# A change to a kernel

A Trainium2 kernel in raw Bass. Each change is traced through the code before it is run; then its result is given, and at the end why.

## The inputs

From the reference program:

~~~python
D_MODEL = 1024
BATCH = 1
SEQ = 256
DEPTH = 2
DEC_BATCH = 8
DEC_SEQ = 1
PAST_LEN = 256
PAGE_SIZE = 128
D_POOL = D_MODEL // 2
POOL_WINDOWS = (2, 4, 8, 16)
POOL_GROUP = D_POOL // len(POOL_WINDOWS)
POOL_HIST = max(POOL_WINDOWS) - 1
D_CONV = D_MODEL // 2
CONV_WIDTH = 3
HEAD_DIM = 64
N_HEADS = D_MODEL // HEAD_DIM
N_KV = 4
GROUP = N_HEADS // N_KV
D_ATTN = N_HEADS * HEAD_DIM
D_KV = N_KV * HEAD_DIM
ROT_DIM = HEAD_DIM // 4
ROPE_THETA = 500000.0
CMP_LEN = 32
CMP_STRIDE = 16
SEL_LEN = 64
N_SEL = 8
WINDOW = 512
Q_BLOCK = 64
FORCE_SCORE = 1.0e4
LN_EPS = 1e-5
ALPHA = (2 * DEPTH) ** 0.25
BETA = (8 * DEPTH) ** -0.25
IN_SIZES = (D_POOL, D_POOL,
            D_CONV, D_CONV, D_CONV, D_CONV,
            D_ATTN, D_KV, D_KV, D_KV, D_KV, D_KV, D_KV, 3 * N_HEADS, D_ATTN,
            3 * D_MODEL)
D_IN = sum(IN_SIZES)
kernel_name = 'nsa_pool_conv_gated_hybrid_step'
~~~

The reference program's inputs, by name, type and shape:

~~~text
x_prompt: float32 [1, 256, 1024]
x_sample: float32 [8, 1, 1024]
cache_k_cmp: float32 [2, 20, 128, 4, 64]
cache_v_cmp: float32 [2, 20, 128, 4, 64]
cache_k_sel: float32 [2, 20, 128, 4, 64]
cache_v_sel: float32 [2, 20, 128, 4, 64]
page_table: int32 [8, 2]
state_k_win: float32 [2, 8, 256, 4, 64]
state_v_win: float32 [2, 8, 256, 4, 64]
state_pool: float32 [2, 8, 15, 512]
state_conv: float32 [2, 8, 2, 512]
w_in: float32 [2, 1024, 9776]
pool_w: float32 [2, 4, 128, 128]
pool_scale: float32 [2, 512]
conv_w: float32 [2, 3, 512]
cmp_pe: float32 [2, 2, 32, 64]
cmp_w: float32 [2, 2, 2048, 64]
proj_a: float32 [2, 512, 1024]
proj_b: float32 [2, 512, 1024]
proj_c: float32 [2, 1024, 1024]
w_out: float32 [2, 1024, 1024]
ln_g: float32 [2, 1024]
ln_b: float32 [2, 1024]
~~~

## The kernel

This version passes the check below. Parts that the changes do not touch are left out, as marked.

~~~python
from contextlib import ExitStack
import numpy as np
import concourse.bass as bass
from concourse import mybir
F32 = mybir.dt.float32
F32R = mybir.dt.float32r
BF16 = mybir.dt.bfloat16
I32 = mybir.dt.int32
ALU = mybir.AluOpType
ACT = mybir.ActivationFunctionType
AX_X = mybir.AxisListType.X
P = 128
DEPTH = 2
D_MODEL = 1024
SEQ = 256
NB = 8
T = SEQ + NB
PAST = 256
KEYS = PAST + 1
HD = 64
HEADS = 16
PAIRS = HEADS // 2
GP = 2
R = 4
CT = 16
TAPS = 32
CMP_CACHED = NB * 2 * 4 * P // 2
CMP_OWN = 2 * 4 * SEQ // 2
NC = 15
KT8 = D_MODEL // P
ALPHA = (2 * DEPTH) ** 0.25
EPS = 1e-5
QK = HD ** -0.5
MASKED = -1.0e30
FLOOR = -1.0e29
WINDOWS = (2, 4, 8, 16)
HIST = 15
KC, VC, KS, KW, VS, VW, Q, NG = 0, 2, 4, 6, 8, 10, 12, 20
PU, CB, CC, CX, PZ, CZ, AZ = 21, 25, 29, 33, 37, 41, 45
KEPT = 53
LATE = 38
Y_A_HI, Y_B_HI, Y_C_HI, M_HI = VS, CZ, KC, AZ
LATE_PV = 46
ROPED = [KS, KS + 1, KW, KW + 1] + list(range(Q, Q + 8))
ROPE_PAIRS = [KS, KW] + list(range(Q, Q + 8, 2))
RING = 5
K_HI, Q_HI = 2, 6
WARM = 11
PRM = {}
# ... lines 50 to 54 left out
N_PRM = _at
CST = {}
# ... lines 57 to 63 left out
N_CST = _at
ST_PP, ST_PS, ST_CP, ST_CS, N_ST = 0, 60, 540, 548, 612
FIRST_TILES = [*range(KC, VS), *range(Q, NG + 1), *range(VS, Q), *range(NG + 1, 25)]
COMPRESS_STEPS = (
    {16: [("cmp_k", 0)], 18: [("cmp_sum", 0), ("cmp_v", 0)], 19: [("cmp_rope", 0)], 21: [("cmp_sum", 1)]},
    {13: [("cmp_k", 0)], 14: [("cmp_v", 0)], 16: [("cmp_sum", 0)], 18: [("cmp_sum", 1)], 19: [("cmp_rope", 0)]})
AFTER_PLACE = {
# ... lines 71 to 74 left out
AFTER_OUT = {1: [("shift", 0)], 3: [("square", 0), ("square", 1)], 4: [("square", 2), ("square", 3)],
             5: [("square", 4)], 6: [("square", 5)]}
def make_order(l):
    order = []
# ... lines 79 to 84 left out
    for p in range(PAIRS):
# ... lines 86 to 88 left out
        for g2 in range(2):
# ... lines 90 to 109 left out
            if u in POOL_AFTER:
                order.append(("pool", POOL_AFTER.index(u)))
    order += [("turn", HEADS - 2), ("one_cmp_scores", 0), ("one_scores", 0), ("dense", 41), ("turn", HEADS - 1),
              ("dense", 42), ("pv", PAIRS - 1), ("pv_out", PAIRS - 1), ("one_turn", 0), ("conv", 0), ("dense", 43), ("one_pv", 0), ("conv", 1),
              ("dense", 44), ("conv", 2), ("dense", 45), ("one_scores", 1), ("dense", 46), ("one_turn", 1),
# ... lines 115 to 117 left out
              ("dense", 52), ("y_high", 1), ("y_rest", 0), ("y_high", 2)]
    for n in range(3 * GATE_RING):
        order.append(("gate", n))
        order += [[("y_rest", 1), ("y_rest", 2), ("y", 3)], [("y_high", 3)], [("y_rest", 3), ("y", 4)],
                  [("y_high", 4)], [("y_rest", 4), ("y", 5)], [("y_high", 5)], [("y_rest", 5)], [], []][n]
    for i in range(KT8):
        if i >= GATE_RING:
            order += [("gate", 3 * i + j) for j in range(3)]
        order.append(("merge", i))
    for i in range(KT8):
        order += [("out", i)] + AFTER_OUT.get(i, [])
    if l == DEPTH - 1:
        return order + [("mean", 0), ("square", 6), ("square", 7), ("norm", 0)]
    order += [("pre_k", 0), ("pre_k", 1), ("pre_k", 2), ("mean", 0), ("pre_k", 3), ("square", 6), ("square", 7)]
    order += [("pre_k", t) for t in range(4, KT8)] + [("pre_v", t) for t in range(KT8)]
    return order + [("norm", 0)]
POOL_AFTER = (2, 3, 4, 6, 7, 9, 10, 12)
CMP_PV_AFTER = (3, 5)
GATE_RING = 3
COPIES = 4
SHIFT_AT = 2
Y_PARTS = [(CB, Y_B_HI, 4), (PU, Y_A_HI, 4)] + [(Q + 2 * n, Y_C_HI + 2 * n, 2) for n in range(4)]
ORDERS = [make_order(l) for l in range(DEPTH)]
STEPS = [(l, step, i) for l in range(DEPTH) for step, i in ORDERS[l]]
_silu = [s for s in ORDERS[0] if s[0] == "silu" or s[0] == "dense" and s[1] >= AZ]
SIGMOIDS, SIGMOIDS_BEFORE = len(_silu), {s: n + 1 for n, s in enumerate(_silu)}
SLOTS_OF_STEP = {"dense": 1, "cmp_k": 1, "cmp_v": 1, "gate": 1, "merge": 2, "out": 1, "pre_k": 1, "pre_v": 1}
COMPRESS = ("cmp_k", "cmp_v", "pre_k", "pre_v")
SLOT_OF, SLOTS, SPLIT_SLOTS = {}, 0, []
for _l, _step, _i in STEPS:
    if _step in SLOTS_OF_STEP and not (_step in ("pre_k", "pre_v") and _i):
        SLOT_OF[_l, _step, _i] = SLOTS
        if _step not in COMPRESS:
            SPLIT_SLOTS += range(SLOTS, SLOTS + SLOTS_OF_STEP[_step])
        SLOTS += SLOTS_OF_STEP[_step]
SPLIT_NO = {n: d for d, n in enumerate(SPLIT_SLOTS)}
SPLITS = len(SPLIT_SLOTS)
HI_RING = 3
D0, D1, SA, SB, PT0, PT1, OT, MI = range(8)
def banks_of(l, step, i):
    if step in ("pre_k", "pre_v"):
        return [] if i else [(PT0, PT1)[step == "pre_v"]]
    if l and step in ("cmp_k", "cmp_v"):
# ... lines 161 to 165 left out
    if step == "merge":
        return [SA, SB, PT0] if i % 2 == 0 else [PT1, OT, MI]
    if step == "out":
        return [(KEPT + 3 * KT8 + i) % 2]
    if step in ("turn", "cmp_pv"):
        return [PT0, PT1]
    if step == "scores":
        return [SA, SB, MI]
    if step == "pv":
        return [OT]
    if step == "mix":
        return [(SA, SB, PT0, PT1)[i]]
    if step == "v_rows":
        return [(PT0, PT1)[i]]
    if step == "one_scores":
        return [(SA, PT0)[i]]
    if step == "one_turn":
        return [(PT1, SB)[i]]
    if step == "one_pv":
        return [OT] if i else []
    return {"v_new": [OT], "cmp_k": [SA, SB], "gates": [MI],
            "cmp_v": [OT, PT0], "cmp_rope": [MI],
            "cmp_vrows": [SB], "cmp_scores": [SA], "cmp_back": [PT1], "cmp_turn": [PT0], "one_cmp_scores": [SB],
            "one_cmp_turn": [MI], "one_out": [MI]}.get(step, [])
def plan_fills():
    fill, total = {}, [0] * 8
    for l, step, i in STEPS:
        for j, b in enumerate(banks_of(l, step, i)):
            total[b] += 1
            fill[l, step, i, j] = (b, total[b])
    return fill
FILL = plan_fills()
BY_SLOT = set(SLOTS_OF_STEP)
def filled_count(l, step, i, j):
    bank, k = FILL[l, step, i, j]
    return bank, sum(1 for (_, s, _, _), (b, m) in FILL.items() if b == bank and m <= k and s not in BY_SLOT)
def plan_splits():
    split = {}
    for l, step, i in STEPS:
        if (l, step, i) in SLOT_OF and step not in COMPRESS:
            used = [SPLIT_NO[SLOT_OF[l, step, i] + j] for j in range(SLOTS_OF_STEP[step])]
            split[l, step, i] = [d + 2 for d in used if d + 2 < SPLITS]
    for l in range(DEPTH):
        for p in range(PAIRS):
            split[l, "scores", p] = split.pop((l, "dense", 25 + 2 * p))
        for n, tile in enumerate(FIRST_TILES):
            for step, i in COMPRESS_STEPS[l].get(n, []):
                if step in ("cmp_k", "cmp_v"):
                    split[l, step, i] = split.pop((l, "dense", FIRST_TILES[n + 1]))
        split[l, "norm", 0] = split[l, "out", KT8 - 1]
        split[l, "out", KT8 - 1], split[l, "out", KT8 - 2] = split[l, "out", KT8 - 2], []
    return split
SPLIT_AT = plan_splits()
SWAP_AFTER = {SLOT_OF[l, "dense", n + 1] + 1: (l, n) for l in range(DEPTH) for n in [KC, VC] + ROPE_PAIRS}
PARAMS_AT = {SLOT_OF[l, "dense", RING]: l for l in range(DEPTH)}
CROSS_AFTER = {SLOT_OF[l, step, 0] + l: (l, n) for l in range(DEPTH) for n, step in enumerate(("cmp_k", "cmp_v"))}
ROPE_Z = [0, 2, 0, 2, 4, 6]
VECTOR_STEPS = 100
def trunk(nc, x_in, weights, params, consts, pages, kcmp, vcmp, ksel, vsel, kwin, vwin,
          y_out, kv_out, state_out, kwin_out, vwin_out):
    n_pool = kcmp.shape[1]
    with ExitStack() as ctx:
        def sb(name, shape, dt=F32):
            return ctx.enter_context(nc.sbuf_tensor(name, shape, dt))
        def sem(name):
            return ctx.enter_context(nc.semaphore(name))
        bank = [ctx.enter_context(nc.psum_tensor(f"bank{b}", [P, 512], F32)) for b in range(8)]
        def shared(name, shape, at, dt=F32R):
            return nc.alloc_sbuf_tensor_at(name, shape, dt, offset=at)
        x_hi = sb("x_hi", [P, KT8, T], F32R)
# ... lines 236 to 245 left out
        ring_at = nc.sbuf_base
        ring = sb("ring", [P, RING, KT8, P])
        w_lo = shared("w_lo", [P, RING, KT8, P], ring_at)
        w_hi = sb("w_hi", [P, HI_RING, KT8, P], F32R)
        cache_a = sb("cache_a", [P, 10 * GP * PAST])
        cache_b = sb("cache_b", [P, 10 * GP * PAST])
        prm = sb("prm", [P, N_PRM])
        cst = sb("cst", [P, N_CST])
        page = sb("page", [1, NB * 2], I32)
        causal_b = sb("causal_b", [P, P], BF16)
        ident_b = sb("ident_b", [P, P], BF16)
        ones = sb("ones", [P, P])
        eps = sb("eps", [P, 1])
        v_rows = sb("v_rows", [P, 2, 4 * P])
        v_new_c = sb("v_new_c", [P, GP, 2, NB])
        v_new = sb("v_new", [2 * NB, GP * P])
        gate = sb("gate", [P, 99])
        gate_d = sb("gate_d", [P, NB, HEADS])
        kc_all = sb("kc_all", [P, GP, NB + 1, CT])
        vc_all = sb("vc_all", [P, GP, NB + 1, CT])
        vc_rep = sb("vc_rep", [P, GP, 8, CT])
        kc_bd = sb("kc_bd", [P, GP, 2, CT])
        vc_one = sb("vc_one", [P, GP, P])
        bias = sb("bias", [P, 2])
        tmp = sb("tmp", [P, 3, 288])
# ... lines 271 to 288 left out
        rstd = sb("rstd", [P, T])
        z_shift, z_sum, mean_sq = tmp[:, 0, 0:T], tmp[:, 1, 0:T], tmp[:, 2, 0:T]
        NE = HIST + SEQ
# ... lines 292 to 321 left out
        def c(name):
            at, n = CST[name]
            return cst[:, at:at + n]
        def pr(name, i=0, n=None):
            at, size = PRM[name]
            return prm[:, at + i:at + i + (size if n is None else n)]
        ident, perm = c("ident"), c("perm")
# ... lines 329 to 339 left out
        output_ready, last_ready, centered = sem("output_ready"), sem("last_ready"), sem("centered")
        scaled, residual = sem("scaled"), sem("residual")
# ... lines 342 to 362 left out
        k_new_ready = sem("k_new_ready")
        one_max_ready, one_exped, one_probs = sem("one_max_ready"), sem("one_exped"), sem("one_probs")
        sel_v_used = sem("sel_v_used")
        sigmoids = sem("sigmoids")
        pooled, convolved = sem("pooled"), sem("convolved")
        y_ready = sem("y_ready")
        y_hi_ready, y_split = sem("y_hi_ready"), sem("y_split")
        m_hi_ready, m_split = sem("m_hi_ready"), sem("m_split")
        merged, squared, std_ready = sem("merged"), sem("squared"), sem("std_ready")
        mean_ready, squared_sum = sem("mean_ready"), sem("squared_sum")
        shift_sum, shift_ready, shifted = sem("shift_sum"), sem("shift_ready"), sem("shifted")
        z_summed, squares_summed = sem("z_summed"), sem("squares_summed")
        mean_squared, var_ready = sem("mean_squared"), sem("var_ready")
        state_ready, state_staged = sem("state_ready"), sem("state_staged")
        pool_goes = sem("pool_goes")
        k_stored, v_stored, state_stored, win_copied, y_stored = (
            sem("k_stored"), sem("v_stored"), sem("state_stored"), sem("win_copied"), sem("y_stored"))
        block = ctx.enter_context(nc.Block())
        def wait_slot(eng, l, step, i, j=None):
            s = SLOT_OF[l, step, i] + (SLOTS_OF_STEP[step] - 1 if j is None else j)
            eng.wait_ge(slots_done, RING + s + 1)
        def wait_filled(eng, l, step, i, j=0):
            b, k = filled_count(l, step, i, j)
            eng.wait_ge(filled[b], k)
        def wait_emptied(eng, l, step, i, j=0):
            b, k = FILL[l, step, i, j]
            eng.wait_ge(emptied[b], k)
        @block.sync
        def _(sp):
            def load(row, i):
                return sp.dma_start(ring[:, i % RING, :, :], weights[row].rearrange("a p (k n) -> (a p) k n", k=KT8)
                                    ).then_inc(landed[i % RING], 16)
            def swap(l, first):
                for n in (first, first + 1):
                    wait_emptied(sp, l, "dense", n)
                if first in ROPE_PAIRS:
                    u = ROPE_PAIRS.index(first)
                    if u == 0:
                        sp.wait_ge(z_clear, 1)
                    if 2 <= u < 4:
                        sp.wait_ge(roped, l * len(ROPED) + 2 * (u - 1))
                    if u >= 4:
                        sp.wait_ge(cmp_swapped, 2 * l + u - 3)
                    dst = ROPE_Z[u]
                    for at in (0, 8, HD, HD + 8):
# ... lines 408 to 410 left out
                else:
                    if first == KC:
                        sp.wait_ge(z_clear, 1)
                    dst = 4 if first == KC else 6
                    for at in (0, HD):
                        sp.dma_start(z[HD - at:2 * HD - at, dst:dst + 2, 0:SEQ], h[at:at + HD, first:first + 2, 0:SEQ]
                                     ).then_inc(own_landed[first // VC], 16)
            def cross(l, which):
                for j in range(1 if l else 2):
                    wait_emptied(sp, l, ("cmp_k", "cmp_v")[which], 0, j)
                if l:
                    wait_emptied(sp, l - 1, ("pre_k", "pre_v")[which], 0)
                for at in (0, HD):
                    sp.dma_start(other[HD - at:2 * HD - at, which], halves[at:at + HD, which]
                                 ).then_inc(other_landed[which], 16)
            load(slice(0, 1), 0)
            for k in range(KT8 // 2):
                part = slice(2 * k, 2 * k + 2)
                sp.dma_start(m[:, part, :], x_in[:, part, :]).then_inc(x_loaded[k], 16)
            load(slice(1, 2), 1)
            for n in range(2, SLOTS):
                before = n - RING
                if before >= 0:
                    sp.wait_ge(slots_done, RING + before + 1)
                load(slice(n, n + 1), n)
                if before in SWAP_AFTER:
                    swap(*SWAP_AFTER[before])
                if before in CROSS_AFTER:
                    cross(*CROSS_AFTER[before])
                if n in PARAMS_AT:
                    l = PARAMS_AT[n]
                    sp.wait_ge(x_ready, (l + 1) * (KT8 // 2))
                    sp.dma_start(prm[:, :], params[l]).then_inc(params_loaded, 16)
            for k in range(KT8 // 2):
                part = slice(2 * k, 2 * k + 2)
                if k < KT8 // 2 - 1:
                    sp.wait_ge(output_ready, k + 1)
                else:
                    sp.wait_ge(last_ready, 1)
                sp.dma_start(y_out[:, part, :], m[:, part, :]).then_inc(y_stored, 16)
            sp.wait_ge(y_stored, KT8 // 2 * 16)
        @block.gpsimd
        def _(pool):
            pool.dma_start(page[:, :], pages).then_inc(pages_loaded, 16)
            pool.memset(ones[:, :], 1.0 / D_MODEL).then_inc(ones_ready, 1)
            pool.memset(eps[:, :], EPS)
            pool.memset(zf, 0.0).then_inc(z_clear, 1)
            for which in range(2):
                pool.memset(own_rows[which][:, :, 1, :], 0.0)
            for t in (kc_all, vc_all, kc_bd):
                dims = " ".join("abcd"[:len(t.shape) - 1])
                pool.memset(t[tuple(slice(None) for _ in t.shape)].rearrange(f"p {dims} -> p ({dims})"), 0.0)
            pool.memset(p_cmp[:, :], 0.0)
            pool.wait_ge(landed[RING - 1], 16)
            pool.dma_start(cst[:, :], consts).then_inc(consts_loaded, 16)
            pool.wait_ge(consts_loaded, 16)
            pool.tensor_copy(causal_b[:, :], c("causal"))
            pool.tensor_copy(ident_b[:, :], ident).then_inc(tables_ready, 1)
            pool.wait_ge(pages_loaded, 16)
            def load_pages(l, cache, dst_of, landed_sem):
                with pool.Fori(0, NB) as b:
                    for half in range(2):
                        pg = pool.value_load(page[0:1, bass.ds(b * 2 + half, 1)], min_val=0, max_val=n_pool - 1)
                        pool.dma_start(dst_of(b, half), cache[bass.ds(l, 1), bass.ds(pg, 1)].rearrange(
                            "a b p n -> (a b p) n" if len(cache.shape) == 4 else "a b p g n -> (a b p) g n")
                            ).then_inc(landed_sem, 16)
            def cmp_dst(view):
                return lambda b, half: view[:, bass.ds(b * 2 + half, 1), :].rearrange("p s t -> p (s t)")
            def go():
                pool.sem_inc(pool_goes, 1)
            for l in range(DEPTH):
                if l == 0:
                    pool.wait_ge(x_ready, KT8 // 2)
                    go()
                    load_pages(l, kcmp, cmp_dst(cmp_view[0]), cmp_k_landed)
                    load_pages(l, vcmp, cmp_dst(cmp_view[1]), cmp_v_landed)
# ... lines 487 to 490 left out
                pool.wait_ge(max_ready, l * HEADS + 2)
                wait_slot(pool, l, "cmp_k", 0)
                go()
                load_pages(l, ksel, lambda b, half: k_one[:, bass.ds(b, 1), :, half * P:half * P + P].rearrange(
# ... lines 495 to 549 left out
                if l + 1 < DEPTH:
                    wait_filled(pool, l, "one_scores", 1)
                    wait_emptied(pool, l, "merge", 0)
                    go()
                    load_pages(l + 1, kcmp, cmp_dst(cmp_view[0]), cmp_k_landed)
                    wait_filled(pool, l, "one_pv", 1)
                    go()
                    load_pages(l + 1, vcmp, cmp_dst(cmp_view[1]), cmp_v_landed)
                for i in range(1, KT8 - 1):
                    if i == 1:
                        pool.wait_ge(shifted, l + 1)
                    else:
                        wait_emptied(pool, l, "out", i)
                    go()
                    pool.tensor_tensor(z_sum, z_sum if i > 1 else z[:, 0, :], z[:, i, :], ALU.add).then_inc(z_summed, 1)
                    pool.wait_ge(squared, l * KT8 + i + 1)
                    go()
                    pool.tensor_tensor(h[:, 0, :], h[:, 0, :], h[:, i, :], ALU.add).then_inc(squares_summed, 1)
                    pool.wait_ge(z_summed, l * (KT8 - 2) + i)
                    pool.wait_ge(squares_summed, l * (KT8 - 2) + i)
            pool.wait_ge(win_copied, 2 * COPIES * DEPTH * 16)
            pool.wait_ge(k_stored, DEPTH * 16)
            pool.wait_ge(v_stored, DEPTH * 16)
            pool.wait_ge(state_stored, DEPTH * 16)
        @block.tensor
        def _(pe):
            pe.sem_inc(slots_done, RING)
            def keep_warm(times, columns):
                for n in range(times):
                    pe.matmul(bank[OT][:, 0:columns], ones[:, :], c("rope_c")[:, 0:columns] if columns > P else ones[:, :],
                              start=True, stop=True)
            pe.wait_ge(ones_ready, 1)
            keep_warm(WARM, P)
            for l in range(DEPTH):
                def weight(i):
                    s = i % RING
                    pe.wait_ge(landed[s], (i // RING + 1) * 16)
                    return ring[:, s]
                def split_weight_at(i):
                    d = SPLIT_NO[i]
                    pe.wait_ge(w_lo_ready, d + 1)
                    return w_hi[:, d % HI_RING], w_lo[:, i % RING]
                def out_bank(step, i, j=0):
                    b, k = FILL[l, step, i, j]
                    if k > 1:
                        pe.wait_ge(emptied[b], k - 1)
                    return bank[b]
                def done(ins, step, i, j=0):
                    b, _ = FILL[l, step, i, j]
                    ins.then_inc(filled[b], 1)
                def product(out, w, rhs, k0=0, kn=KT8, ready=None):
                    w_high, w_rest = w
                    for k in range(kn):
                        if ready:
                            ready(k)
                        high, rest = rhs(k)
                        pe.matmul(out, w_high[:, k0 + k, :], high, start=(k == 0), stop=False)
                        pe.matmul(out, w_rest[:, k0 + k, :], high, start=False, stop=False)
                        ins = pe.matmul(out, w_high[:, k0 + k, :], rest, start=False, stop=(k == kn - 1))
                    return ins
                def own_scores(out, n, keys):
                    for q in range(2):
                        for gp in range(GP):
                            for b4 in range(4):
                                b = 4 * q + b4
                                ins = pe.matmul(out[32 * b4:32 * b4 + 32, 0:n], q_pad[:, b, gp, :], keys(b, gp),
                                                start=(q == 0 and gp == 0), stop=(q == 1 and gp == 1),
                                                skip_group_check=True)
                    return ins
                def cached_tap(out, w, which, tap):
                    return pe.matmul(out[:, 0:CMP_CACHED // KT8].rearrange("p (n m) -> p n m", m=32), w[:, tap, :],
                                     tap_view[which][:, tap], start=(tap == 0), stop=(tap == KT8 - 1))
                def x_tile(k):
                    return x_hi[:, k, :], x_lo[:, k, :]
                for step, i in ORDERS[l]:
# ... lines 625 to 749 left out
                        def factors(rows, part):
                            q_high, k_high = z_r[rows, Q_HI + i % 2, :], z_r[rows, K_HI:K_HI + 4, :]
                            q_rest, k_rest = h_r[rows, tile, :], h_r[rows, KS:KS + 4, :]
                            return ((q_high, k_high), (q_rest, k_high), (q_high, k_rest))[part]
                        def late_scores(g2, br, part):
                            q_of, k_of = factors(slice(g2 * HD, g2 * HD + HD), part)
                            pe.matmul(late[g2][:, br * 2 * P:(br + 1) * 2 * P], q_of[:, P:2 * P],
                                      k_of[:, 2 * br + gp, 0:2 * P], start=(br == 0 and part == 0), stop=False,
                                      skip_group_check=True)
                        def early_scores(g2, part):
                            q_of, k_of = factors(slice(g2 * HD, g2 * HD + HD), part)
                            return pe.matmul(early[:, g2 * 2 * P:(g2 + 1) * 2 * P].rearrange("p (a n) -> p a n", a=2),
                                             q_of[:, 0:P], k_of[:, gp:gp + 3:2, 0:P],
                                             start=(g2 == 1 and part == 0), stop=False, skip_group_check=True)
                        def masked(bank_, parts, j):
                            done(pe.matmul(parts, ident_b[:, :],
                                           causal_b[:, :].unsqueeze(1).to_broadcast([P, parts.shape[1], P]),
                                           start=False, stop=True, skip_group_check=True), step, i, j)
# ... lines 768 to 904 left out
                    elif step == "out":
                        def merge_tile(k):
                            return h_r[:, M_HI + k, :], m_lo[:, k, :]
                        def shift_at(k):
                            if k == SHIFT_AT:
                                wait_emptied(pe, l, "out", 0)
                                pe.matmul(bank[SA][:, 0:T], ones[:, :], z[:, 0, :], start=True, stop=True
                                          ).then_inc(shift_sum, 1)
# ... lines 913 to 916 left out
                        elif i == 0:
                            outs = [out_bank(step, n)[:, 0:T] for n in range(2)]
                            ws = []
                            for ks in (range(0, KT8 - 1), range(KT8 - 1, KT8)):
                                for n in range(2):
                                    if n == len(ws):
                                        ws.append(split_weight_at(SLOT_OF[l, step, n]))
                                    for k in ks:
# ... lines 925 to 927 left out
                                        w_high, w_rest = ws[n]
                                        pe.matmul(outs[n], w_high[:, k, :], high, start=(k == 0), stop=False)
                                        pe.matmul(outs[n], w_rest[:, k, :], high, start=False, stop=False)
                                        ins = pe.matmul(outs[n], w_high[:, k, :], rest, start=False,
                                                        stop=(k == KT8 - 1))
                                    if k == KT8 - 1:
                                        ins.then_inc(slots_done, 1)
                    elif step == "square":
                        if i == KT8 - 2:
                            pe.wait_ge(squares_summed, (l + 1) * (KT8 - 2))
                            pe.matmul(bank[SB][:, 0:T], ones[:, :], h[:, 0, :], start=True, stop=False)
                        elif i == KT8 - 1:
                            pe.wait_ge(squared, (l + 1) * KT8)
                            pe.matmul(bank[SB][:, 0:T], ones[:, :], h[:, i, :], start=False, stop=True
                                      ).then_inc(squared_sum, 1)
                    elif step == "mean":
                        pe.wait_ge(shift_ready, l + 1)
                        pe.wait_ge(z_summed, l * (KT8 - 2) + KT8 - 2)
                        pe.matmul(bank[SA][:, 0:T], ones[:, :], z_sum, start=True, stop=False)
                        wait_emptied(pe, l, "out", KT8 - 1)
                        pe.matmul(bank[SA][:, 0:T], ones[:, :], z[:, KT8 - 1, :], start=False, stop=True
                                  ).then_inc(mean_ready, 1)
        @block.scalar
        def _(act):
            def round_weight(slot, d):
                act.activation(w_hi[:, d % HI_RING], ring[:, slot % RING], ACT.Copy).then_inc(w_hi_ready, 1)
            act.wait_ge(landed[0], 16)
            round_weight(0, 0)
            for k in range(KT8 // 2):
                act.wait_ge(x_loaded[k], 16)
                act.activation(x_hi[:, 2 * k:2 * k + 2, :], m[:, 2 * k:2 * k + 2, :], ACT.Copy
                               ).then_inc(x_hi_ready, 1)
            act.wait_ge(landed[1], 16)
            round_weight(1, 1)
            for l in range(DEPTH):
                def emptied_by(ins, step, i, j=0):
                    ins.then_inc(emptied[FILL[l, step, i, j][0]], 1)
                def cached_out(layer, step, which):
                    b = FILL[layer, step, 0, 0][0]
                    src = bank[b][:, :].rearrange("p (b t g n) -> p t b g n", b=NB, t=2, g=4)
                    for t in range(2):
                        ins = act.activation(halves[:, which, 0:NB, :, 8 * t:8 * t + 8], src[:, t], ACT.Copy)
                    ins.then_inc(emptied[b], 1)
                def round_next(step, i, which=None):
                    for n, d in enumerate(SPLIT_AT.get((l, step, i), [])):
                        if which is not None and n != which:
                            continue
                        slot = SPLIT_SLOTS[d]
                        act.wait_ge(landed[slot % RING], (slot // RING + 1) * 16)
                        if d >= HI_RING:
                            act.wait_ge(slots_done, RING + SPLIT_SLOTS[d - HI_RING] + 1)
                        round_weight(slot, d)
                for step, i in ORDERS[l]:
                    if step != "norm":
                        round_next(step, i)
                    if step == "dense":
# ... lines 984 to 989 left out
                        if i >= AZ:
                            act.activation(h[:, i, :], src, ACT.Sigmoid).then_inc(sigmoids, 1)
                        else:
                            if i == NG:
# ... lines 994 to 1071 left out
                    elif step == "one_cmp_scores":
                        act.wait_ge(one_max_ready, 3 * l + 1)
                        act.activation(p_cmp[:, 0:NC], bank[SB][:, 0:NC], ACT.Exp, bias=one_max[:, 2:3],
                                       accum_out=one_sum[:, 2:3]).then_inc(emptied[SB], 1)
                    elif step == "one_scores":
                        act.wait_ge(one_max_ready, 3 * l + 2 + i)
# ... lines 1078 to 1100 left out
                    elif step == "gate":
# ... lines 1102 to 1104 left out
                        wait_slot(act, l, step, i)
                        emptied_by(act.activation(g[:, tile % GATE_RING, j, :], bank[FILL[l, step, i, 0][0]][:, 0:T],
                                                  ACT.Sigmoid), step, i)
                    elif step == "merge":
                        act.wait_ge(merged, l * KT8 + i + 1)
                        act.activation(h_r[:, M_HI + i, :], m[:, i, :], ACT.Copy).then_inc(m_hi_ready, 1)
                    elif step == "shift":
                        act.wait_ge(shift_sum, l + 1)
                        act.activation(z_shift, bank[SA][:, 0:T], ACT.Copy, scale=float(KT8)).then_inc(shift_ready, 1)
                        act.activation(rstd[:, 0:1], eps[:, :], ACT.Sqrt)
                    elif step == "square":
                        if i < 2:
                            act.wait_ge(shifted, l + 1)
                        else:
                            wait_emptied(act, l, "out", i)
                        act.activation(h[:, i, :], z[:, i, :], ACT.Square).then_inc(squared, 1)
                    elif step == "norm":
                        act.wait_ge(mean_ready, l + 1)
                        act.activation(mean_sq, bank[SA][:, 0:T], ACT.Square).then_inc(mean_squared, 1)
                        act.wait_ge(var_ready, l + 1)
                        act.activation(rstd[:, :], rstd[:, :], ACT.Sqrt, bias=eps[:, :]).then_inc(std_ready, 1)
                        round_next(step, i)
                        for n in range(KT8 - 2 if l == DEPTH - 1 else KT8):
                            if n % 2 == 0:
                                act.wait_ge(scaled, l * 4 + n // 2 + 1)
                            if l == DEPTH - 1:
                                ins = act.activation(m[:, n, :], z[:, n, :], ACT.Identity, bias=pr("ln_b", n, 1),
                                                     scale=pr("ln_g", n, 1))
                            else:
                                ins = act.activation(x_hi[:, n, :], z[:, n, :], ACT.Identity, bias=pr("ln_b", n, 1))
                            if n % 2:
                                ins.then_inc(output_ready if l == DEPTH - 1 else x_hi_ready, 1)
        @block.vector
        def _(dve):
            def rest_of_weight(slot, d):
                dve.tensor_tensor(w_lo[:, slot % RING], ring[:, slot % RING], w_hi[:, d % HI_RING].bitcast(F32),
                                  ALU.subtract).then_inc(w_lo_ready, 1)
            def rest_of_input(k):
                dve.tensor_tensor(x_lo[:, 2 * k:2 * k + 2, :], m[:, 2 * k:2 * k + 2, :],
                                  x_hi[:, 2 * k:2 * k + 2, :].bitcast(F32), ALU.subtract).then_inc(x_ready, 1)
            dve.wait_ge(w_hi_ready, 1)
            rest_of_weight(0, 0)
            for k in range(KT8 // 2):
# ... lines 1148 to 1151 left out
            for l in range(DEPTH):
                steps = [0]
                def link(ins):
                    steps[0] += 1
                    ins.then_inc(vector_step, 1)
                    dve.wait_ge(vector_step, l * VECTOR_STEPS + steps[0])
                def emptied_by(ins, step, i, j=0):
                    ins.then_inc(emptied[FILL[l, step, i, j][0]], 1)
                    wait_emptied(dve, l, step, i, j)
                def rest_next(step, i, which=None):
                    for n, d in enumerate(SPLIT_AT.get((l, step, i), [])):
                        if which is not None and n != which:
                            continue
                        dve.wait_ge(w_hi_ready, d + 1)
                        rest_of_weight(SPLIT_SLOTS[d], d)
                for step, i in ORDERS[l]:
# ... lines 1168 to 1272 left out
                    elif step == "cmp_back":
# ... lines 1274 to 1285 left out
                        dve.tensor_tensor(cs[:, :, :], cs[:, :, :], c_max[:, :].unsqueeze(2).to_broadcast([P, 32, CT]),
                                          ALU.subtract).then_inc(cmp_shifted, 1)
                        dve.wait_ge(cmp_shifted, l + 1)
                    elif step == "k_split":
                        dve.wait_ge(k_stored, (l + 1) * 16)
                        dve.wait_ge(k_hi_ready, l + 1)
                        dve.tensor_tensor(h_r[:, KS:KS + 4, 0:SEQ], h[:, KS:KS + 4, 0:SEQ],
                                          z_r[:, K_HI:K_HI + 4, 0:SEQ].bitcast(F32), ALU.subtract).then_inc(k_split, 1)
                    elif step == "q_split":
                        dve.wait_ge(q_hi_ready, l * PAIRS + i + 1)
                        dve.tensor_tensor(h_r[:, Q + i, 0:SEQ], h[:, Q + i, 0:SEQ],
                                          z_r[:, Q_HI + i % 2, 0:SEQ].bitcast(F32), ALU.subtract).then_inc(q_split, 1)
                    elif step == "cmp_sums":
                        dve.wait_ge(cmp_exped, l + 1)
                        link(dve.tensor_reduce(c_sum[:, :], cs[:, :, :], AX_X, ALU.add))
                        link(dve.tensor_scalar(c_sum[:, :], c_sum[:, :], 1e-30, None, ALU.max))
                        link(dve.reciprocal(c_sum[:, :], c_sum[:, :]))
                        wait_emptied(dve, l, "gates", 0)
                        link(dve.tensor_tensor(c_sum[:, :].rearrange("p (q n) -> p q n", q=2),
                                               c_sum[:, :].rearrange("p (q n) -> p q n", q=2),
# ... lines 1306 to 1309 left out
                    elif step == "scores":
# ... lines 1311 to 1314 left out
                        dve.tensor_reduce(u_max[:, :, 2:4], bank[MI][:, :].rearrange("p (g a n) -> p g a n", g=2, a=2),
                                          AX_X, ALU.max, negate=True).then_inc(max_ready, 1)
                        wait_filled(dve, l, step, i, 1)
                        dve.tensor_reduce(u_max[:, 1, 0:2], bank[SB][:, :].rearrange("p (a n) -> p a n", a=2),
                                          AX_X, ALU.max, negate=True).then_inc(max_ready, 1)
                        dve.wait_ge(max_ready, l * HEADS + 2 * i + 2)
                    elif step == "exp":
                        if i % 2 == 0:
                            rest_next("scores", i // 2)
                    elif step == "scale":
                        if i == HEADS // 2:
                            wait_slot(dve, l, "cmp_k", 0)
                            dve.tensor_copy(k_one[:, :, :, PAST], h[:, KS:KS + 2, SEQ:T].rearrange("p g b -> p b g")
                                            ).then_inc(k_new_ready, 1)
# ... lines 1329 to 1484 left out
                    elif step == "y_rest":
                        lo, hi, tiles = Y_PARTS[i]
                        dve.wait_ge(y_hi_ready, len(Y_PARTS) * l + i + 1)
                        dve.tensor_tensor(h_r[:, lo:lo + tiles, :], h[:, lo:lo + tiles, :],
                                          h_r[:, hi:hi + tiles, :].bitcast(F32), ALU.subtract).then_inc(y_split, 1)
                    elif step == "merge":
                        rest_next(step, i, 0)
# ... lines 1492 to 1517 left out
                    elif step == "out":
                        if i == 2:
                            dve.wait_ge(shift_ready, l + 1)
                            dve.tensor_tensor(z[:, 0:2, :], z[:, 0:2, :], z_shift.unsqueeze(1).to_broadcast([P, 2, T]),
                                              ALU.subtract).then_inc(shifted, 1)
                            dve.wait_ge(shifted, l + 1)
                        psum = bank[FILL[l, step, i, 0][0]][:, 0:T]
# ... lines 1525 to 1533 left out
                    elif step == "norm":
                        def center(first, n):
                            part = z[:, first:first + n, :]
                            dve.tensor_tensor(part, part, bank[SA][:, 0:T].unsqueeze(1).to_broadcast([P, n, T]),
                                              ALU.subtract).then_inc(centered, 1)
                        if l == DEPTH - 1:
                            dve.wait_ge(mean_squared, l + 1)
                            center(0, 2)
                        dve.wait_ge(mean_squared, l + 1)
                        dve.wait_ge(squared_sum, l + 1)
                        dve.tensor_tensor(rstd[:, :], bank[SB][:, 0:T], mean_sq, ALU.subtract).then_inc(var_ready, 1)
                        dve.wait_ge(var_ready, l + 1)
                        if l == DEPTH - 1:
                            center(2, 2)
                        else:
                            center(0, 4)
                        dve.wait_ge(centered, 2 * l + (2 if l == DEPTH - 1 else 1))
                        dve.wait_ge(std_ready, l + 1)
                        link(dve.reciprocal(rstd[:, :], rstd[:, :]))
                        dve.wait_ge(state_stored, (l + 1) * 16)
                        for k in range(4):
                            if k == 2:
                                center(4, 4)
                                dve.wait_ge(centered, 2 * l + (3 if l == DEPTH - 1 else 2))
                            if l == DEPTH - 1:
                                part = z[:, 2 * k:2 * k + 2, :]
                                dve.tensor_tensor(part, part, rstd[:, :].unsqueeze(1).to_broadcast([P, 2, T]), ALU.mult
                                                  ).then_inc(scaled, 1)
                                continue
                            for n in (2 * k, 2 * k + 1):
                                ins = dve.scalar_tensor_tensor(out=z[:, n, :], in0=z[:, n, :],
                                                               scalar=pr("ln_g", n, 1), in1=rstd[:, :],
                                                               op0=ALU.mult, op1=ALU.mult)
                            ins.then_inc(scaled, 1)
                        if l == DEPTH - 1:
                            dve.wait_ge(scaled, (l + 1) * 4)
                            for n in (KT8 - 2, KT8 - 1):
                                ins = dve.tensor_scalar(m[:, n, :], z[:, n, :], pr("ln_g", n, 1), pr("ln_b", n, 1),
                                                        ALU.mult, ALU.add)
                            ins.then_inc(last_ready, 1)
                            break
                        dve.wait_ge(scaled, (l + 1) * 4)
                        rest_next(step, i)
                        for k in range(4):
                            dve.wait_ge(x_hi_ready, (l + 1) * 4 + k + 1)
                            for n in (2 * k, 2 * k + 1):
                                ins = dve.scalar_tensor_tensor(out=x_lo[:, n, :], in0=z[:, n, :],
                                                               scalar=pr("ln_b", n, 1),
                                                               in1=x_hi[:, n, :].bitcast(F32),
                                                               op0=ALU.add, op1=ALU.subtract)
                            ins.then_inc(x_ready, 1)
                        dve.wait_ge(x_ready, (l + 2) * 4)
                assert steps[0] == VECTOR_STEPS, f"VECTOR_STEPS is {steps[0]}"
def _constants():
    t = {k: np.zeros((P, n), np.float32) for k, (_, n) in CST.items()}
# ... lines 1589 to 1628 left out
def kernel(**inputs):
# ... lines 1630 to 1632 left out
    D = DEPTH
    def tiles(w):
        _, kk, n = w.shape
        return w.reshape(D, kk // P, P, n // P, P).transpose(0, 3, 2, 1, 4).reshape(D, n // P, P, kk // P * P)
# ... lines 1637 to 1642 left out
    def part(name, n):
        return w_in[:, :, at[name]:at[name] + n]
# ... lines 1645 to 1662 left out
    def by_part(v, n):
        return v.reshape(D, n, P).transpose(0, 2, 1)
# ... lines 1665 to 1674 left out
    def cache_cols(v):
        return v.reshape(D, pool_n, P, GP, P).transpose(0, 1, 4, 3, 2)
    def cache_chunks(v):
        return v.reshape(D, pool_n, KT8, 2, KT8, 4, HD).transpose(0, 1, 3, 6, 4, 5, 2).reshape(D, pool_n, P, 4 * HD)
# ... lines 1679 to 1690 left out
    for name in arrays:
        arrays[name] = np.ascontiguousarray(arrays[name])
        args.append(nc.dram_tensor(name + "_dram", arrays[name].shape, mybir.dt.from_np(arrays[name].dtype),
                                   kind="ExternalInput").ap())
    for name, shape in outs.items():
        args.append(nc.dram_tensor(name + "_dram", shape, F32, kind="ExternalOutput").ap())
# ... lines 1697 to 1703 left out
    def p_of(v):
        return v[:, 0:SEQ].reshape(D, 1, SEQ, 4, HD)
    def s_of(v):
        return v[:, SEQ:T].reshape(D, NB, 1, 4, HD)
# ... lines 1708 to 1720 left out
~~~

## The check

Each version is built for the chip and then run in the instruction-level simulator with its race detector on. The run must end, and the outputs must be finite and agree with the reference within bounds. A version can fail by a data race, a semaphore race, a deadlock, NaN or inf, wrong values, a read of memory that it has not written, or a refusal by the build. The simulator fills memory that was never written with NaN and refuses most reads of bytes that still belong to an earlier tile.

## Change 1, to the kernel above

~~~diff
--- before.py
+++ after.py
@@ -127,7 +127,7 @@
     for i in range(KT8):
         order += [("out", i)] + AFTER_OUT.get(i, [])
     if l == DEPTH - 1:
-        return order + [("mean", 0), ("square", 6), ("square", 7), ("norm", 0)]
+        return order + [("mean", 0), ("square", 6), ("square", 7), ("centre", 0), ("norm", 0)]
     order += [("pre_k", 0), ("pre_k", 1), ("pre_k", 2), ("mean", 0), ("pre_k", 3), ("square", 6), ("square", 7)]
     order += [("pre_k", t) for t in range(4, KT8)] + [("pre_v", t) for t in range(KT8)]
     return order + [("norm", 0)]
@@ -183,7 +183,7 @@
         return [(PT1, SB)[i]]
     if step == "one_pv":
         return [OT] if i else []
-    return {"v_new": [OT], "cmp_k": [SA, SB], "gates": [MI],
+    return {"v_new": [OT], "cmp_k": [SA, SB], "gates": [MI], "centre": [PT0, PT1, OT, MI],
             "cmp_v": [OT, PT0], "cmp_rope": [MI],
             "cmp_vrows": [SB], "cmp_scores": [SA], "cmp_back": [PT1], "cmp_turn": [PT0], "one_cmp_scores": [SB],
             "one_cmp_turn": [MI], "one_out": [MI]}.get(step, [])
@@ -220,7 +220,7 @@
 PARAMS_AT = {SLOT_OF[l, "dense", RING]: l for l in range(DEPTH)}
 CROSS_AFTER = {SLOT_OF[l, step, 0] + l: (l, n) for l in range(DEPTH) for n, step in enumerate(("cmp_k", "cmp_v"))}
 ROPE_Z = [0, 2, 0, 2, 4, 6]
-VECTOR_STEPS = 100
+VECTOR_STEPS = 99
 def trunk(nc, x_in, weights, params, consts, pages, kcmp, vcmp, ksel, vsel, kwin, vwin,
           y_out, kv_out, state_out, kwin_out, vwin_out):
     n_pool = kcmp.shape[1]
@@ -255,6 +255,7 @@
         causal_b = sb("causal_b", [P, P], BF16)
         ident_b = sb("ident_b", [P, P], BF16)
         ones = sb("ones", [P, P])
+        less_ones = sb("less_ones", [P, P])
         eps = sb("eps", [P, 1])
         v_rows = sb("v_rows", [P, 2, 4 * P])
         v_new_c = sb("v_new_c", [P, GP, 2, NB])
@@ -372,6 +373,7 @@
         mean_ready, squared_sum = sem("mean_ready"), sem("squared_sum")
         shift_sum, shift_ready, shifted = sem("shift_sum"), sem("shift_ready"), sem("shifted")
         z_summed, squares_summed = sem("z_summed"), sem("squares_summed")
+        rstd_ready, last_centred, pool_scaled = sem("rstd_ready"), sem("last_centred"), sem("pool_scaled")
         mean_squared, var_ready = sem("mean_squared"), sem("var_ready")
         state_ready, state_staged = sem("state_ready"), sem("state_staged")
         pool_goes = sem("pool_goes")
@@ -445,8 +447,8 @@
                 part = slice(2 * k, 2 * k + 2)
                 if k < KT8 // 2 - 1:
                     sp.wait_ge(output_ready, k + 1)
-                else:
-                    sp.wait_ge(last_ready, 1)
+                if k >= KT8 // 2 - 2:
+                    sp.wait_ge(last_ready, k - KT8 // 2 + 3)
                 sp.dma_start(y_out[:, part, :], m[:, part, :]).then_inc(y_stored, 16)
             sp.wait_ge(y_stored, KT8 // 2 * 16)
         @block.gpsimd
@@ -461,6 +463,7 @@
                 dims = " ".join("abcd"[:len(t.shape) - 1])
                 pool.memset(t[tuple(slice(None) for _ in t.shape)].rearrange(f"p {dims} -> p ({dims})"), 0.0)
             pool.memset(p_cmp[:, :], 0.0)
+            pool.memset(less_ones[:, :], -1.0 / D_MODEL)
             pool.wait_ge(landed[RING - 1], 16)
             pool.dma_start(cst[:, :], consts).then_inc(consts_loaded, 16)
             pool.wait_ge(consts_loaded, 16)
@@ -567,6 +570,11 @@
                     pool.tensor_tensor(h[:, 0, :], h[:, 0, :], h[:, i, :], ALU.add).then_inc(squares_summed, 1)
                     pool.wait_ge(z_summed, l * (KT8 - 2) + i)
                     pool.wait_ge(squares_summed, l * (KT8 - 2) + i)
+            pool.wait_ge(rstd_ready, DEPTH)
+            for n in (KT8 - 2, KT8 - 1):
+                pool.wait_ge(last_centred, n - KT8 + 3)
+                go()
+                pool.tensor_tensor(z[:, n, :], z[:, n, :], rstd[:, :], ALU.mult).then_inc(pool_scaled, 1)
             pool.wait_ge(win_copied, 2 * COPIES * DEPTH * 16)
             pool.wait_ge(k_stored, DEPTH * 16)
             pool.wait_ge(v_stored, DEPTH * 16)
@@ -940,6 +948,12 @@
                             pe.wait_ge(squared, (l + 1) * KT8)
                             pe.matmul(bank[SB][:, 0:T], ones[:, :], h[:, i, :], start=False, stop=True
                                       ).then_inc(squared_sum, 1)
+                    elif step == "centre":
+                        for j in range(4):
+                            out = out_bank(step, i, j)[:, 0:T]
+                            pe.matmul(out, ident, z[:, 4 + j, :], start=True, stop=False)
+                            pe.matmul(out, less_ones[:, :], z_sum, start=False, stop=False)
+                            done(pe.matmul(out, less_ones[:, :], z[:, KT8 - 1, :], start=False, stop=True), step, i, j)
                     elif step == "mean":
                         pe.wait_ge(shift_ready, l + 1)
                         pe.wait_ge(z_summed, l * (KT8 - 2) + KT8 - 2)
@@ -1124,7 +1138,12 @@
                         act.wait_ge(var_ready, l + 1)
                         act.activation(rstd[:, :], rstd[:, :], ACT.Sqrt, bias=eps[:, :]).then_inc(std_ready, 1)
                         round_next(step, i)
-                        for n in range(KT8 - 2 if l == DEPTH - 1 else KT8):
+                        if l == DEPTH - 1:
+                            for n in (KT8 - 2, KT8 - 1):
+                                wait_filled(act, l, "centre", 0, n - 4)
+                                act.activation(z[:, n, :], bank[FILL[l, "centre", 0, n - 4][0]][:, 0:T], ACT.Copy
+                                               ).then_inc(last_centred, 1)
+                        for n in range(KT8 - 3 if l == DEPTH - 1 else KT8):
                             if n % 2 == 0:
                                 act.wait_ge(scaled, l * 4 + n // 2 + 1)
                             if l == DEPTH - 1:
@@ -1132,7 +1151,7 @@
                                                      scale=pr("ln_g", n, 1))
                             else:
                                 ins = act.activation(x_hi[:, n, :], z[:, n, :], ACT.Identity, bias=pr("ln_b", n, 1))
-                            if n % 2:
+                            if n % 2 or l == DEPTH - 1 and n == KT8 - 4:
                                 ins.then_inc(output_ready if l == DEPTH - 1 else x_hi_ready, 1)
         @block.vector
         def _(dve):
@@ -1549,12 +1568,22 @@
                             center(0, 4)
                         dve.wait_ge(centered, 2 * l + (2 if l == DEPTH - 1 else 1))
                         dve.wait_ge(std_ready, l + 1)
-                        link(dve.reciprocal(rstd[:, :], rstd[:, :]))
+                        dve.reciprocal(rstd[:, :], rstd[:, :]).then_inc(rstd_ready, 1)
+                        dve.wait_ge(rstd_ready, l + 1)
                         dve.wait_ge(state_stored, (l + 1) * 16)
                         for k in range(4):
-                            if k == 2:
+                            if k == 2 and l < DEPTH - 1:
                                 center(4, 4)
-                                dve.wait_ge(centered, 2 * l + (3 if l == DEPTH - 1 else 2))
+                                dve.wait_ge(centered, 2 * l + 2)
+                            if l == DEPTH - 1 and k == 3:
+                                continue
+                            if l == DEPTH - 1 and k == 2:
+                                for n in (2 * k, 2 * k + 1):
+                                    wait_filled(dve, l, "centre", 0, n - 4)
+                                    src = bank[FILL[l, "centre", 0, n - 4][0]][:, 0:T]
+                                    ins = dve.tensor_tensor(z[:, n, :], src, rstd[:, :], ALU.mult)
+                                ins.then_inc(scaled, 1)
+                                continue
                             if l == DEPTH - 1:
                                 part = z[:, 2 * k:2 * k + 2, :]
                                 dve.tensor_tensor(part, part, rstd[:, :].unsqueeze(1).to_broadcast([P, 2, T]), ALU.mult
@@ -1566,11 +1595,14 @@
                                                                op0=ALU.mult, op1=ALU.mult)
                             ins.then_inc(scaled, 1)
                         if l == DEPTH - 1:
-                            dve.wait_ge(scaled, (l + 1) * 4)
-                            for n in (KT8 - 2, KT8 - 1):
+                            dve.wait_ge(scaled, l * 4 + 3)
+                            for n in range(KT8 - 3, KT8):
+                                if n > KT8 - 3:
+                                    dve.wait_ge(pool_scaled, n - KT8 + 3)
                                 ins = dve.tensor_scalar(m[:, n, :], z[:, n, :], pr("ln_g", n, 1), pr("ln_b", n, 1),
                                                         ALU.mult, ALU.add)
-                            ins.then_inc(last_ready, 1)
+                                if n != KT8 - 2:
+                                    ins.then_inc(last_ready, 1)
                             break
                         dve.wait_ge(scaled, (l + 1) * 4)
                         rest_next(step, i)
~~~

### Trace

1. Hunks in diff order.
- `make_order`: the last layer gains `("centre", 0)` between `("square", 7)` and `("norm", 0)`.
- `banks_of`: centre takes PT0, PT1, OT, MI.
- `VECTOR_STEPS` 100 to 99.
- New SBUF `less_ones` [P, P] F32 (512 bytes a partition); new semaphores `rstd_ready`, `last_centred`, `pool_scaled`.
- SP: output DMA waits on `output_ready` and `last_ready`.
- Pool: memset of `less_ones`; at the end two multiplies into `z[:, 6]`, `z[:, 7]`.
- PE: branch `centre`, twelve matmuls into four banks.
- ACT norm: copies OT, MI into z 6, 7; output loop cut to tiles 0..4; `output_ready` moved.
- DVE norm: `rstd_ready` replaces a link; last-layer `center(4, 4)` goes; tiles 4, 5 scaled from PSUM; final affine on tiles 5, 6, 7.

2. Bank plan. `plan_fills` walks STEPS, so keys `(1, "centre", 0, j)` for j = 0..3 give PT0, PT1, OT, MI. `out` uses only D0 and D1, as `[(KEPT + 3 * KT8 + i) % 2]`, so the previous counted fills are merge 6 (PT0) and merge 7 (PT1, OT, MI). `out_bank` waits `emptied[b] >= k - 1`. Does every earlier fill get emptied? Layer 0's merge fills of these banks are followed by layer 1 fills that needed the same counts, and the same merge code runs in layer 1; its emptying lines are left out. No emptying depends on norm, so the wait can be met before centre.

3. Filled counts. `done(...)` increments `filled[b]` once per j. `wait_filled` counts fills whose step is not in `BY_SLOT`; merges are in it and signal through `slots_done`, centre is not. Thus centre's target is exactly one more than the previous counted fill on each bank. Each waiter (DVE for j = 0, 1; ACT for j = 2, 3) names `n - 4`: n = 4 gives PT0, 5 PT1, 6 OT, 7 MI. The indices agree.

4. PE reads. Are z 4..7 and `z_sum` final? Just before, `mean` waits `z_summed >= l*6 + 6` = 12 and `wait_emptied(pe, l, "out", KT8 - 1)`. The Pool loop builds z0 + z1, then adds z2..z6, so `z_sum` covers tiles 0..6 and the z 7 matmul supplies the rest. `less_ones` holds -1/1024, giving z[4+j] minus the mean, the quantity that `center` produced by subtracting SA. `z_shift` is `tmp[:, 0]` and `z_sum` `tmp[:, 1]`, so they are distinct. Lines writing z in `out` are partly left out, but mean already reads z 7 under that wait.

5. Who writes `less_ones` before PE? `pool.memset(less_ones[:, :], -1.0 / D_MODEL)` carries no increment of its own. Later Pool instructions do, for instance the `z_summed` ones that PE waits on. The Trainium skill's PSUM page says GpSimdE's queue is strict FIFO; its GPSIMD page warns that consecutive Pool instructions are no barrier between cores, but an instruction completes only when all eight cores are done with it. Each core takes its share of the memset first, so a completed `z_summed` addition implies a completed memset.

6. Operands. `ident` is a slice of `cst`, F32, and z is F32 as used with `ones` in `mean`; output is 264 fp32 columns, 1056 bytes of a 2048-byte bank. Each of the four groups starts with `start=True`, ends with `stop=True`, and has its bank to itself; SA and SB groups are closed earlier. The identity is symmetric, so transposition does not matter. DVE's multiply takes one PSUM input and one SBUF input. Pool touches only SBUF.

7. Overwrites of z. Could a copy overwrite a tile PE still reads? z 7 is read by all four groups, but ACT writes z 7 only after group j = 3's last matmul. z 6 is read by group 2 only, and ACT writes it after that group. DVE writes z 4 after group 0 and z 5 after group 1; no later group reads them. Squares of z 4..7 and Pool's sums precede centre through `squares_summed >= 12` and `squared >= 16`, which PE waits on in square 6 and 7. Early `center(0, 2)` and `center(2, 2)` touch tiles 0..3, which centre does not read.

8. PSUM collisions in norm. DVE reads SA, SB, PT0, PT1; ACT reads SA, then OT, MI; PE may still write a later bank of the four. DVE's SA reads come after `mean_squared`, incremented by ACT's SA read. No bank has two engines unordered.

9. Pool tail. `rstd_ready` goes 1 (layer 0), 2 (layer 1); Pool waits 2. For n = 6 it needs `last_centred >= 1`, for n = 7 `>= 2`; ACT increments in that order. DVE then waits `pool_scaled >= 1` before tile 6 and `>= 2` before tile 7. ACT does not read tiles 6, 7 afterwards, since `range(KT8 - 3)` is 0..4. `go()` increments `pool_goes`; any waiter is in unseen lines, and extra increments come last.

10. DVE counts, last layer. `centered`: layer 0 adds 2, layer 1 adds 2, and the wait is 2*1 + 2 = 4. In layer 0 the first wait is 1, the second 2. `scaled` starts at 4: k = 0, 1, 2 give 5, 6, 7; k = 3 is skipped. The wait `l * 4 + 3` = 7 matches. ACT waits 5 at n = 0, 6 at n = 2, 7 at n = 4, which is met. Removing one `link` in each layer gives 99 in both; the assert and base `l * VECTOR_STEPS` follow.

11. Output. ACT increments `output_ready` at n = 1, 3 and 4, so 1, 2, 3. DVE increments `last_ready` after n = 5 and n = 7, so 1, 2. SP: k = 0 waits 1, k = 1 waits 2, k = 2 waits output 3 and last 1 (tiles 4 and 5), k = 3 waits last 2. Tile 6's write precedes tile 7's on the FIFO Vector queue. m 5 now comes from DVE, after the same history as m 6, 7: m's last earlier reads precede `norm`.

12. Is `state_stored` now bypassed? ACT and Pool may write z 6, 7 before it. All of z was already rewritten in `out` (step `square` reads it, `center` edits tiles 0..3 before that wait), so staged state cannot depend on z 6, 7 surviving. Writes to m still follow it in DVE's order or through `scaled`.

13. Cycle check. ACT gives `std_ready` before waiting on centre; PE's centre needs only earlier work. DVE reaches `scaled` without ACT's copies; Pool needs `rstd_ready` and the copies; DVE's tile 6 needs Pool. The chain is acyclic. ACT and DVE meet the step name `centre` with an empty `SPLIT_AT` entry and no visible branch.

14. Weighing: nothing found fails. The riskiest access is ACT's overwrite of `z[:, 7]`, closed by `wait_filled(act, l, "centre", 0, n - 4)` on the final group. What remains is unseen lines and the growth of 512 bytes and three semaphores. The forecast is a pass.

Verdict before the run: it passes the check (chance of passing: 86 in 100).

### Result

The version passed the check. It also gave the right result on a Trainium2 chip.

## Why change 1 passed

A near version failed with a data race:

~~~text
PsumBankConflict: PSUM bank conflict (core 0): DVE READ(bank2) and the earlier Activation READ(bank2) both use PSUM bank 2, partitions 0-31, and nothing orders them: the earlier instruction is Activation instruction #652 and engine DVE is only synchronized with Activation instructions through #651.
Prior Instruction I-9600 : ACT Activation out=[dt.float32@mean_copy_set:[[264, 128], [1, 264]]] in=[dt.float32@bank2_set:[[512, 128], [1, 264]], 0, 1, 0] func=ActivationFunctionType.Copy  update:S[mean_copied]++1
[cut]
~~~

From that version to this one (the hunks that bear on the fault; 2 others are left out):

~~~diff
--- before.py
+++ after.py
@@ -184,5 +184,5 @@
     if step == "one_pv":
         return [OT] if i else []
-    return {"v_new": [OT], "cmp_k": [SA, SB], "gates": [MI], "centre": [PT0, PT1],
+    return {"v_new": [OT], "cmp_k": [SA, SB], "gates": [MI], "centre": [PT0, PT1, OT, MI],
             "cmp_v": [OT, PT0], "cmp_rope": [MI],
             "cmp_vrows": [SB], "cmp_scores": [SA], "cmp_back": [PT1], "cmp_turn": [PT0], "one_cmp_scores": [SB],
@@ -573,14 +571,7 @@
                     pool.wait_ge(z_summed, l * (KT8 - 2) + i)
                     pool.wait_ge(squares_summed, l * (KT8 - 2) + i)
-            pool.wait_ge(mean_copied, 1)
-            for n in (KT8 - 2, KT8 - 1):
-                if n == KT8 - 1:
-                    wait_filled(pool, DEPTH - 1, "centre", 0, 1)
-                    pool.wait_ge(squared_sum, DEPTH)
-                go()
-                pool.tensor_tensor(z[:, n, :], z[:, n, :], mean_copy[:, :], ALU.subtract).then_inc(pool_centered, 1)
             pool.wait_ge(rstd_ready, DEPTH)
             for n in (KT8 - 2, KT8 - 1):
-                pool.wait_ge(pool_centered, n - KT8 + 3)
+                pool.wait_ge(last_centred, n - KT8 + 3)
                 go()
                 pool.tensor_tensor(z[:, n, :], z[:, n, :], rstd[:, :], ALU.mult).then_inc(pool_scaled, 1)
@@ -959,5 +950,5 @@
                                       ).then_inc(squared_sum, 1)
                     elif step == "centre":
-                        for j in range(2):
+                        for j in range(4):
                             out = out_bank(step, i, j)[:, 0:T]
                             pe.matmul(out, ident, z[:, 4 + j, :], start=True, stop=False)
@@ -1145,9 +1136,12 @@
                         act.wait_ge(mean_ready, l + 1)
                         act.activation(mean_sq, bank[SA][:, 0:T], ACT.Square).then_inc(mean_squared, 1)
-                        if l == DEPTH - 1:
-                            act.activation(mean_copy[:, :], bank[SA][:, 0:T], ACT.Copy).then_inc(mean_copied, 1)
                         act.wait_ge(var_ready, l + 1)
                         act.activation(rstd[:, :], rstd[:, :], ACT.Sqrt, bias=eps[:, :]).then_inc(std_ready, 1)
                         round_next(step, i)
+                        if l == DEPTH - 1:
+                            for n in (KT8 - 2, KT8 - 1):
+                                wait_filled(act, l, "centre", 0, n - 4)
+                                act.activation(z[:, n, :], bank[FILL[l, "centre", 0, n - 4][0]][:, 0:T], ACT.Copy
+                                               ).then_inc(last_centred, 1)
                         for n in range(KT8 - 3 if l == DEPTH - 1 else KT8):
                             if n % 2 == 0:
~~~

The likeliest break was bank SA (bank 2) at the start of the last layer's `norm`, where ACT and DVE both read it. In this version ACT's only read of SA there is `act.activation(mean_sq, bank[SA][:, 0:T], ACT.Square).then_inc(mean_squared, 1)`. DVE runs `dve.wait_ge(mean_squared, l + 1)` before `center(0, 2)`, so the increment covers every ACT access.

The near version put a second ACT read of SA after that increment: `act.activation(mean_copy[:, :], bank[SA][:, 0:T], ACT.Copy).then_inc(mean_copied, 1)`. In the hunks shown only Pool waits on `mean_copied`. The message fits: #652, updating `mean_copied`, is the copy; DVE was synchronised through #651, by the order of the code the Square. The DVE read is likely `center(0, 2)`, which the message does not name.

Here that copy is gone. PE forms the centred tiles 6 and 7 in OT and MI. ACT alone reads those, after `wait_filled`; DVE alone reads PT0 and PT1.

The rule is in the message and in the Trainium skill's PSUM page: two engines on one bank and quadrant collide, two reads included. The near version on a chip: not run. This version passed both the simulator and the chip.

The trace in hindsight. Step 8 decided it: it gave each engine's banks and set DVE's SA reads after ACT's single SA read through `mean_squared`, the order that the near version lacked. Step 14 named the overwrite of `z[:, 7]` as the riskiest access instead; that is closed as stated, but the near version's run shows SA to be the easier place to break.

The recounts hold: `scaled` 5, 6, 7; `centered` 4; `output_ready` 1 to 3; `last_ready` 1, 2.

Steps 2, 9, 11 and 12 leaned on left-out lines (the merge emptying, any waiter on `pool_goes`, the last reads of m, the writes of z in `out`). The passing run settles these for the simulator, as it does the space left for `less_ones` and the three semaphores.

To carry over. When work is moved between engines around a PSUM bank, check that the semaphore another engine waits on is incremented by the last access to that bank, a second read included, or by a later compute instruction of the same engine, since reads by two engines collide too.
